# Transformer layer with adaptive norms, mixed attention heads and routed experts

A Trainium2 kernel in raw Bass, and a series of changes to it. Each change is traced through the code, then its result is given.

Each engine runs its own instruction stream, and counted semaphores order every hand-over between them. The tensor engine does projections, transposes and matmuls into eight PSUM banks, while the vector and scalar engines evacuate the banks, normalise rows and apply activations. A router assigns four experts per token, and the vector engine turns the ranks into tables for a runtime number of passes. In each pass weights stream through a six-slot ring and are split into high and low parts by the scalar, vector and pool engines. The tensor engine multiplies these parts, the pool engine gathers the token rows by indirect DMA, and the expert outputs are finally gathered back per token.

## The inputs

The reference program's inputs, by name, type and shape:

~~~text
x: float32 [1, 512, 1024]
c: float32 [1, 1024]
norm1_gain: float32 [1, 1024]
norm2_gain: float32 [1, 1024]
ada_w: float32 [1, 1024, 6144]
ada_b: float32 [1, 6144]
w_in: float32 [1, 1024, 2308]
attn_sinks: float32 [1, 8]
forget_bias: float32 [1, 4]
mix_out_gain: float32 [1, 1024]
w_out: float32 [1, 1024, 1024]
router_w: float32 [1, 1024, 32]
router_b: float32 [1, 32]
expert_w_gate_up: float32 [1, 32, 1024, 2048]
expert_b_gate_up: float32 [1, 32, 2048]
expert_w_down: float32 [1, 32, 1024, 1024]
expert_b_down: float32 [1, 32, 1024]
final_gain: float32 [1024]
~~~

## The kernel

This version passes the check below. Parts that the changes do not touch are left out, as marked.

~~~python
from contextlib import ExitStack
import concourse.bass as bass
from concourse import mybir
F32 = mybir.dt.float32
F32R = mybir.dt.float32r
I32 = mybir.dt.int32
U32 = mybir.dt.uint32
ALU = mybir.AluOpType
ACT = mybir.ActivationFunctionType
AX = mybir.AxisListType
P = 128
SEQ, D = 512, 1024
NT, NK = SEQ // P, D // P
HD = 64
CW = 512
SWA_Q, SWA_KV, FOX, SB = 8, 2, 4, 4
HEADS = SWA_Q + FOX + SB
NE, TOPK = 32, 4
MAX_PASSES = NE + (SEQ * TOPK - NE) // P
NP_TAB = MAX_PASSES + 1
AB = 3
LIMIT, ALPHA, EPS = 7.0, 1.702, 1e-5
NEG = -1e30
QSCALE = HD ** -0.5
SLOTS = 6
KQ = 2
SPLITS = 8
GU_CHUNKS, DN_CHUNKS = 2 * D // CW, D // CW
CHUNKS = GU_CHUNKS + DN_CHUNKS
UPC = NK // KQ
UNITS = CHUNKS * UPC
POOL_Q = 1
USEMS = 8
UTURNS = UNITS // USEMS
LEAD = 2
C_QA, C_KA, C_VA = 0, 512, 640
C_QF, C_KF, C_VF, C_FL = 768, 1024, 1280, 1536
C_QS, C_KS, C_VS = 1540, 1796, 2052
KB = 1024
def build_program(nc, x, c, norm1_gain, norm2_gain, ada_w, ada_b, w_in, attn_sinks, forget_bias,
                  mix_out_gain, w_out, router_w, router_b, w_gu, b_gu, w_dn, b_dn, final_gain, out):
    ctx = ExitStack()
    with ctx:
        base = (nc.sbuf_base + 31) // 32 * 32
        def at(name, shape, dt, offset):
            return nc.alloc_sbuf_tensor_at(name, shape, dt, offset=base + offset)
        ring = at("ring", [P, SLOTS, NK, CW], F32, 0)
        cursor = [96 * KB]
        def small(name, shape, dt):
            size = 4
            for s in shape[1:]:
                size *= s
            t = at(name, shape, dt, cursor[0])
            cursor[0] += (size + 31) // 32 * 32
            return t
# ... lines 56 to 61 left out
        etab = small("etab", [P, NP_TAB], F32)
        etab_i = small("etab_i", [P, NP_TAB], I32)
        iota_p = small("iota_p", [P, NP_TAB], F32)
        iota_e = small("iota_e", [P, NE], F32)
        ybase = small("ybase", [P, NP_TAB], F32)
        ybase_i = small("ybase_i", [P, NP_TAB], I32)
        warm = small("warm", [P, 8], F32)
        passes_i = small("passes_i", [P, 1], I32)
        my_slot = small("my_slot", [P, NT, TOPK], F32)
        my_slot_i = small("my_slot_i", [P, NT, TOPK], I32)
        gate = small("gate", [P, NT, TOPK], F32)
        ssq = small("ssq", [P, 8], F32)
        rstd = small("rstd", [P, 8], F32)
# ... lines 75 to 154 left out
        m = [R0]
        def moe(name, shape, dt):
            size = 4
            for s in shape[1:]:
                size *= s
            t = at(name, shape, dt, m[0])
            m[0] += size
            return t
        w_hi = moe("w_hi", [P, SPLITS, KQ, CW], F32R)
        w_lo = moe("w_lo", [P, SPLITS, KQ, CW], F32R)
        aT_hi = moe("aT_hi", [P, NK, P], F32R)
        aT_lo = moe("aT_lo", [P, NK, P], F32R)
        glu = moe("glu", [P, 2, CW // 2], F32)
        lin = moe("lin", [P, 2, CW // 2], F32)
        sig = moe("sig", [P, 2, CW // 2], F32)
        prod = moe("prod", [P, 2, CW // 2], F32)
        act_out = moe("act_out", [P, 2, CW // 2], F32)
        y_row = moe("y_row", [P, D], F32)
        assert m[0] == R4, (m[0], R4)
        x_rows = moe("x_rows", [P, D], F32)
        xT_hi = moe("xT_hi", [P, NK, P], F32R)
        xT_lo = moe("xT_lo", [P, NK, P], F32R)
        bgu_hi = moe("bgu_hi", [P, CW], F32R)
        bgu_lo = moe("bgu_lo", [P, CW], F32R)
        pick = moe("pick", [P, NT, P], F32)
        ids = moe("ids", [P, 8], I32)
        pass_slots = moe("pass_slots", [P, P], F32)
        pick_e = moe("pick_e", [P, P], F32R)
        assert base + m[0] <= nc.sbuf_usable_end, (base + m[0], nc.sbuf_usable_end)
        y_tok = ring
        res_f = at("res_f", [P, NT, D], F32, R2)
        gate2_f = at("gate2_f", [P, D], F32, R2 + 16 * KB)
        gain_f = at("gain_f", [P, D], F32, R2 + 20 * KB)
        acc = at("acc", [P, 2, D], F32, R2 + 24 * KB)
        junk_f = at("junk_f", [P, D], F32, R2 + 32 * KB)
        bank = [ctx.enter_context(nc.psum_tensor(f"bank{i}", [P, 512], F32)) for i in range(8)]
        y_dram = nc.dram_tensor("y_slots", [SEQ * TOPK + P, D], F32, kind="Internal").ap()
        h2_dram = nc.dram_tensor("h2_rows", [SEQ, D], F32, kind="Internal").ap()
        res_dram = nc.dram_tensor("residual", [NT, P, D], F32, kind="Internal").ap()
        mod_dram = nc.dram_tensor("mod_row_dram", [1, 4 * D], F32, kind="Internal").ap()
        def sem(name):
            return ctx.enter_context(nc.semaphore(name))
# ... lines 197 to 244 left out
        PROJ = [(0, "T", t * P, qaT[:, t, :], QSCALE) for t in range(4)]
# ... lines 246 to 261 left out
        def ada_chunk(i):
            return [(0, CW, ada_v[:, :, i * CW:(i + 1) * CW])]
        STREAM = [(ada_chunk(i), ada_done, i + 1) for i in range(4)]
# ... lines 265 to 288 left out
        def slot_of(ch):
            return (G0 + ch) % SLOTS
        ADA_STEPS = [(m, k) for m in range(len(ada2_chunk)) for k in range(NK)]
        PER_JOB = -(-len(ADA_STEPS) // (len(PROJ) - 1))
        def ada_chunks_over(j):
            return min((j + 1) * PER_JOB, len(ADA_STEPS)) // NK
        load0 = [loads[slot_of(ch)] + 1 for ch in range(CHUNKS)]
        def expert_chunk(e, ch):
            src, n = (w_gu, ch) if ch < GU_CHUNKS else (w_dn, ch - GU_CHUNKS)
            return src[0, bass.ds(e, 1)].rearrange("a (k p) n -> p (a k) n", p=P)[:, :, n * CW:(n + 1) * CW]
        ATT = [("swa", ch, 0) for ch in range(SEQ // HD)]
# ... lines 300 to 303 left out
        NU = len(ATT)
        N_CONST = 19
        def turns(eng, p):
            return [eng.snap(p * UTURNS + (i + 1)) for i in range(UTURNS + 1)]
        block = ctx.enter_context(nc.Block())
        @block.sync
        def _(sp):
# ... lines 311 to 316 left out
            for ch in range(CHUNKS):
                g = G0 + ch - SLOTS
                sp.wait_ge(STREAM[g][1], STREAM[g][2])
                sp.dma_start(ring[:, slot_of(ch)], expert_chunk(0, ch)).then_inc(ring_loaded[slot_of(ch)], 16)
            sp.wait_ge(tables_ready, 1)
            n_passes = sp.value_load(passes_i[0:1, 0:1], min_val=NE, max_val=MAX_PASSES)
            with sp.Fori(1, n_passes + 1) as p:
# ... lines 324 to 339 left out
        def _(pool):
            g = nc.gpsimd
            g.memset(ident[:], 0.0).then_inc(consts, 1)
            g.memset(ones[:], 1.0).then_inc(consts, 1)
            g.memset(tri_incl[:], 1.0).then_inc(consts, 1)
            g.memset(tri_strict[:], 1.0).then_inc(consts, 1)
            g.memset(low_strict[:], 1.0).then_inc(consts, 1)
            g.memset(causal_add[:], 0.0).then_inc(consts, 1)
            pool.wait_ge(consts, 6)
            for t, cols, base_v, cm, step, keep, fill in (
                    (ident, P, 0, 1, -1, ALU.not_equal, 1.0),
# ... lines 351 to 354 left out
                g.affine_select(out=t[:, 0:cols], in_=t[:, 0:cols], pattern=[[step, cols]], compare_op=keep,
                                fill=fill, base=base_v, channel_multiplier=cm).then_inc(consts, 1)
            pool.wait_ge(consts, 11)
            for h in range(2):
                g.iota(alibi[64 * h:64 * h + 64, 3, :], [[-1, P]], base=HD, channel_multiplier=1,
                       allow_small_or_imprecise_dtypes=True).then_inc(consts, 1)
                pool.wait_ge(consts, 12 + h)
            g.iota(tok_id[:], [[P, NT]], base=0, channel_multiplier=1,
                   allow_small_or_imprecise_dtypes=True).then_inc(consts, 1)
            g.iota(slot_iota[:], [[1, P]], base=0, channel_multiplier=0,
                   allow_small_or_imprecise_dtypes=True).then_inc(consts, 1)
            for h in range(4):
                pool.wait_ge(consts, 15 + h)
                g.iota(expert_of_row[32 * h:32 * h + 32, :], [[0, P]], base=0, channel_multiplier=1,
                       allow_small_or_imprecise_dtypes=True).then_inc(consts, 1)
            pool.wait_ge(consts, N_CONST)
            g.iota(iota_e[:], [[1, NE]], base=0, channel_multiplier=0,
                   allow_small_or_imprecise_dtypes=True).then_inc(consts, 1)
            g.iota(iota_p[:], [[1, NP_TAB]], base=0, channel_multiplier=0,
                   allow_small_or_imprecise_dtypes=True).then_inc(consts, 1)
            def fetch_tokens():
                g.indirect_dma_start(
                    out=x_rows[:], out_offset=None, in_=h2_dram, in_offset=bass.IndirectOffsetOnAxis(ap=ids[:, 0:1], axis=0),
                    bounds_check=SEQ - 1, oob_is_err=True).then_inc(x_rows_got, 16)
            def split_low(j):
                ch, q = divmod(j, UPC)
                g.tensor_tensor(w_lo[:, j % SPLITS], ring[:, slot_of(ch), KQ * q:KQ * q + KQ, :],
                                w_hi[:, j % SPLITS].bitcast(F32), ALU.subtract).then_inc(split_lo[j % USEMS], 1)
            pool.wait_ge(h2_stored, 16 * NT)
            pool.wait_ge(ids_ready, 1)
            fetch_tokens()
            pool.wait_ge(tables_ready, 1)
            for ch in range(LEAD):
                pool.wait_ge(split_hi[ch * UPC + POOL_Q], 1)
                split_low(ch * UPC + POOL_Q)
            n_passes = pool.value_load(passes_i[0:1, 0:1], min_val=NE, max_val=MAX_PASSES)
            with pool.Fori(0, n_passes) as p:
                p1, p2 = pool.snap(p + 1), pool.snap(p + 2)
                nth = [pool.snap(p * GU_CHUNKS + (ch + 1)) for ch in range(GU_CHUNKS)]
                turn = turns(pool, p)
                for step in range(1, CHUNKS + 1):
                    ch = step - 1
                    if ch < GU_CHUNKS:
                        pool.wait_ge(lin_ready[ch], p2 if ch >= 2 else p1)
                        g.tensor_tensor(prod[:, ch % 2], glu[:, ch % 2], lin[:, ch % 2], ALU.mult).then_inc(prod_ready, 1)
                        pool.wait_ge(prod_ready, nth[ch])
                        pool.wait_ge(sig_ready, nth[ch])
                        pool.wait_ge(at_done[(ch + 2) % 4], p1)
                        if ch == 1:
                            pool.wait_ge(xt_done, p1)
                            pool.wait_ge(ids_ready, p2)
                        g.tensor_tensor(act_out[:, ch % 2], prod[:, ch % 2], sig[:, ch % 2], ALU.mult).then_inc(act_ready[ch], 1)
                        if ch == 1:
                            fetch_tokens()
                    j = (step + LEAD - 1) * UPC + POOL_Q
                    pool.wait_ge(split_hi[j % USEMS], turn[j // USEMS])
                    split_low(j % UNITS)
            pool.wait_ge(experts_over, 1)
            for n in range(NT):
                for k in range(TOPK):
                    g.indirect_dma_start(
                        out=ring[:, n].rearrange("p a b -> p (a b)")[:, k * D:(k + 1) * D], out_offset=None,
                        in_=y_dram[0:SEQ * TOPK, :], in_offset=bass.IndirectOffsetOnAxis(ap=my_slot_i[:, n, k:k + 1], axis=0),
                        bounds_check=SEQ * TOPK - 1, oob_is_err=True).then_inc(y_got[n], 16)
        @block.scalar
        def _(sc):
            a = nc.scalar
            chain = [0]
            def link(ins):
                chain[0] += 1
                ins.then_inc(act_chain, 1)
                sc.wait_ge(act_chain, chain[0])
            sc.dma_start(c_col[:, 0, :], c.rearrange("a (k p) -> p (a k)", p=P), allow_slow_non_contiguous=True).then_inc(c_in, 16)
            xv = x[0].rearrange("(n p) d -> p n d", p=P)
            sc.dma_start(x_in[:], xv).then_inc(x_got, 16)
            sc.dma_start(gain[:], norm1_gain.broadcast_to([P, D])).then_inc(gain_got, 16)
            sc.dma_start(mod1[:], ada_b[:, 0:2 * D].broadcast_to([P, 2 * D])).then_inc(mod1_bias, 16)
            sc.dma_start(neg_sink[0:64, :], attn_sinks[:, 0:4].broadcast_to([64, 4])).then_inc(small_got, 16)
            sc.dma_start(neg_sink[64:128, :], attn_sinks[:, 4:8].broadcast_to([64, 4])).then_inc(small_got, 16)
            sc.dma_start(fbias[:], forget_bias.broadcast_to([P, FOX])).then_inc(small_got, 16)
            sc.wait_ge(c_in, 16)
            a.activation(c_col[:, 1, :], c_col[:, 0, :], ACT.Sigmoid).then_inc(c_sig, 1)
# ... lines 437 to 463 left out
            def transposed(u):
                kind, n, _ = ATT[u]
                rows = HD if (kind, n) == ("swa", 0) else P
                cols = SEQ if kind == "swa" else (n + 1) * P
                sc.wait_ge(pt_done, u + 1)
                if u >= AB:
                    sc.wait_ge(pv_done, u - AB + 1)
                a.copy(probT[0:rows, u % AB, 0:cols], bank[3 + u % 2][0:rows, 0:cols]).then_inc(pt_read, 1)
            def outputs(u):
                kind, n, h = ATT[u]
                if kind == "swa" and n % 2 == 1:
                    sc.wait_ge(pv_done, u + 1)
                    a.copy(o[:, n // 2, 0:512], bank[5 + (n // 2) % 2][:]).then_inc(o_read_a, 1)
                if kind == "sb" and h == SB - 1:
                    sc.wait_ge(pv_done, u + 1)
                    a.copy(o[:, n, 768:1024], bank[7 - n % 2][:, 0:256]).then_inc(o_read_a, 1)
# ... lines 480 to 510 left out
            sc.wait_ge(row_stored, 16 * len(ada2_chunk))
            sc.dma_start(mod2[:], mod_dram.broadcast_to([P, 4 * D])).then_inc(late_got, 16)
            sc.dma_start(rw[:], router_w[0].rearrange("(k p) e -> p k e", p=P)).then_inc(late_got, 16)
            sc.dma_start(rb[:], router_b.broadcast_to([P, NE])).then_inc(late_got, 16)
            sc.dma_start(head_gain[:], mix_out_gain.rearrange("a (k p) -> p (a k)", p=P), allow_slow_non_contiguous=True).then_inc(late_got, 16)
            sc.dma_start(gain2[:], norm2_gain.broadcast_to([P, D])).then_inc(late_got, 16)
            sc.dma_start(resid[:], xv).then_inc(x_again, 16)
            sc.dma_start(bdn[:], b_dn[0]).then_inc(bdn_got, 16)
            for n in range(4):
                sc.dma_start(bgu[32 * n:32 * n + 32, :], b_gu[0, :, n * CW:(n + 1) * CW]).then_inc(bgu_got, 16)
            sc.wait_ge(hss_ready, NT)
            a.activation(hss[:], hss[:], ACT.Sqrt).then_inc(hstd_ready, 1)
            def h2_out(n):
                sc.wait_ge(h2_ready, n + 1)
                sc.dma_start(h2_dram[n * P:(n + 1) * P, :], h2_row[:, n]).then_inc(h2_stored, 16)
                for half in range(2):
                    sc.wait_ge(h2t_done, 2 * n + half + 1)
                    a.copy(h2T[:, 4 * half:4 * half + 4, n * P:(n + 1) * P],
                           bank[4 + 2 * (n % 2) + half][:].rearrange("p (k t) -> p k t", k=4)).then_inc(h2t_read, 1)
            for n in range(NT):
                sc.wait_ge(x2_ready, n + 1)
                if n >= 1:
                    sc.wait_ge(ssq_ready, NT + n)
                a.activation(osq[:], resid[:, n], ACT.Square, accum_out=ssq[:, n:n + 1]).then_inc(ssq_ready, 1)
                sc.wait_ge(var_ready, 2 + n)
                a.activation(rstd[:, n:n + 1], ssq[:, 4 + n:5 + n], ACT.Sqrt).then_inc(std_ready, 1)
# ... lines 537 to 542 left out
            def split_high(j):
                ch, q = divmod(j, UPC)
                a.copy(w_hi[:, j % SPLITS], ring[:, slot_of(ch), KQ * q:KQ * q + KQ, :]).then_inc(split_hi[j % USEMS], 1)
            def tokens_high(value):
                sc.wait_ge(xt_done, value)
                a.copy(xT_hi[:, 0:4], bank[6][:].rearrange("p (k t) -> p k t", k=4))
                a.copy(xT_hi[:, 4:8], bank[7][:].rearrange("p (k t) -> p k t", k=4)).then_inc(xt_hi_ready, 1)
            def act_high(ch, p1, p2):
                sc.wait_ge(at_done[ch], p2 if ch >= 2 else p1)
                half = bank[4 + ch % 2][:, 0:256].rearrange("p (k t) -> p k t", k=2)
                a.copy(aT_hi[:, 2 * ch:2 * ch + 2], half).then_inc(at_hi_ready[ch], 1)
# ... lines 554 to 556 left out
            sc.wait_ge(h2_stored, 16 * NT)
            sc.wait_ge(router_done, 1)
            sc.wait_ge(ring_loaded[slot_of(0)], 16 * load0[0])
            for j in range(UPC):
                split_high(j)
            tokens_high(1)
            sc.wait_ge(resid_ready, 2 * NT)
            sc.wait_ge(bgu_ready, 1)
            sc.dma_start(res_dram.rearrange("n p d -> p n d"), resid[:]).then_inc(res_stored, 16)
            sc.wait_ge(ring_loaded[slot_of(1)], 16 * load0[1])
            for j in range(UPC, LEAD * UPC):
# ... lines 568 to 623 left out
        def _(ve):
            v = nc.vector
            chain = [0]
            def link(ins):
                chain[0] += 1
                ins.then_inc(dve_chain, 1)
                ve.wait_ge(dve_chain, chain[0])
            def wide(ap, n, m):
                return ap.unsqueeze(2).broadcast_to([P, n, m])
            ve.wait_ge(c_sig, 1)
            link(v.tensor_tensor(c_col[:, 2, :], c_col[:, 0, :], c_col[:, 1, :], ALU.mult))
            v.tensor_copy(c_rep[:], wide(c_col[:, 2, :], NK, P)).then_inc(c_ready, 1)
            ve.wait_ge(consts, N_CONST)
            link(v.scalar_tensor_tensor(alibi[:, 3, :], alibi[:, 3, :], -1.0, alibi[:, 3, :], ALU.mult, ALU.max))
# ... lines 638 to 676 left out
            def ada_row(m):
                ve.wait_ge(sum_done, m + 1)
                ve.wait_ge(bias_got[m % 2], 16 * (m // 2 + 1))
                v.tensor_tensor(mod_row[:, m % 2], bank[2 + m % 2][0:1, :], mod_row[:, m % 2], ALU.add).then_inc(row_ready, 1)
            for j, (i, kind, cols, dst, scale) in enumerate(PROJ):
# ... lines 682 to 692 left out
                if (i, kind) == (2, "V") and cols[2] == [3 * P]:
                    ve.wait_ge(proj_read, j + 1)
                    v.tensor_tensor(flog[:], flog[:], fbias[:].unsqueeze(1).broadcast_to([P, NT, FOX]), ALU.add).then_inc(fz_ready, 1)
                if j >= 2:
                    for m in range(ada_chunks_over(j - 3), ada_chunks_over(j - 2)):
# ... lines 698 to 712 left out
            def swa_normalize(u):
                n, b = ATT[u][1], u % AB
                first = HD if n == 0 else 0
                ve.wait_ge(exp_ready, 5 * (u + 1))
                link(v.tensor_tensor(lrow[:, n, :], lrow[:, n, :], sinkd[:, n, :], ALU.add))
                link(v.reciprocal(lrow[:, n, :], lrow[:, n, :]))
                if u >= AB:
                    ve.wait_ge(pt_done, u - AB + 1)
                v.tensor_tensor(prob[:, b].rearrange("p (t j) -> p t j", t=4)[:, :, first:],
                                soft[:, b].rearrange("p (t j) -> p t j", t=4)[:, :, first:],
                                wide(lrow[:, n, :], 4, P - first), ALU.mult).then_inc(swa_ready, 1)
            def fox_outputs(u):
                kind, n, h = ATT[u]
                if kind == "fox" and h == FOX - 1:
                    ve.wait_ge(pv_done, u + 1)
                    link(v.reciprocal(lfox[:, n, :], lfox[:, n, :]))
                    v.tensor_tensor(o[:, n, 512:768].rearrange("p (h d) -> p h d", h=FOX),
                                    bank[7 - n % 2][:, 0:256].rearrange("p (h d) -> p h d", h=FOX),
                                    wide(lfox[:, n, :], FOX, HD), ALU.mult).then_inc(o_read_v, 1)
# ... lines 732 to 782 left out
            for n in range(NT):
                for half in range(2):
                    ve.wait_ge(ot_done, 2 * n + half + 1)
                    v.tensor_tensor(oT[:, 4 * half:4 * half + 4, n * P:(n + 1) * P],
                                    bank[4 + 2 * (n % 2) + half][:].rearrange("p (k t) -> p k t", k=4),
                                    wide(head_gain[:, 4 * half:4 * half + 4], 4, P), ALU.mult).then_inc(ot_read, 1)
            ve.wait_ge(x_again, 16)
            for n in range(NT):
                for half in range(2):
                    cs = slice(half * CW, (half + 1) * CW)
                    ve.wait_ge(mix_done, 2 * n + half + 1)
                    v.tensor_tensor(mixt[:], bank[(2 * n + half) % 4][:], gate1[:, cs], ALU.mult).then_inc(mix_read, 1)
                    ve.wait_ge(mix_read, 2 * n + half + 1)
                    add = v.tensor_tensor(resid[:, n, cs], resid[:, n, cs], mixt[:], ALU.add)
                    if half:
# ... lines 798 to 804 left out
                link(v.scalar_tensor_tensor(h2_row[:, n], resid[:, n], rstd[:, n:n + 1], scale2, ALU.mult, ALU.mult))
                v.tensor_tensor(h2_row[:, n], h2_row[:, n], shift2, ALU.add).then_inc(h2_ready, 1)
            def make_pick(dest_col):
                v.tensor_tensor(pick[:], pass_slots[:].unsqueeze(1).broadcast_to([P, NT, P]),
                                dest_col.broadcast_to([P, NT, P]), ALU.is_equal).then_inc(pick_ready, 1)
            def token_ids(value):
                ve.wait_ge(ids_done, value)
                v.tensor_copy(ids[:, 0:1], bank[7][:, 0:1]).then_inc(ids_ready, 1)
            ve.wait_ge(bgu_got, 64)
            odd = bgu[:].rearrange("p (f two) -> p f two", two=2)[:, :, 1]
            link(v.tensor_scalar(odd, odd, 1.0, None, ALU.add))
            link(v.tensor_copy(bgu_hi[:], bgu[:]))
            v.tensor_tensor(bgu_lo[:], bgu[:], bgu_hi[:].bitcast(F32), ALU.subtract).then_inc(bgu_ready, 1)
            ve.wait_ge(bdn_got, 16)
            v.tensor_tensor(bdn[:], bdn[:], gate2[0:NE, :], ALU.mult).then_inc(bdn_ready, 1)
            ve.wait_ge(router_done, 1)
            link(v.tensor_tensor(logit[:], bank[0][:, 0:NT * NE].rearrange("p (n e) -> p n e", n=NT),
                                 rb[:].unsqueeze(1).broadcast_to([P, NT, NE]), ALU.add))
# ... lines 823 to 825 left out
            link(v.tensor_copy(topf[:], topi[:, :, 0:TOPK]))
            v.tensor_tensor(gate[:], top[:, :, 0:TOPK], top[:, :, 0:1].broadcast_to([P, NT, TOPK]), ALU.subtract).then_inc(gate_z, 1)
            ve.wait_ge(consts, N_CONST + 2)
            for n in range(NT):
# ... lines 830 to 847 left out
            link(v.tensor_tensor(dest[:], start[:].unsqueeze(1).broadcast_to([P, NT, NE]),
                                 bank[1][:, 0:NT * NE].rearrange("p (n e) -> p n e", n=NT), ALU.add))
            link(v.scalar_tensor_tensor(dest[:], dest[:], 1.0, mask[:], ALU.add, ALU.mult))
            link(v.tensor_scalar(dest[:], dest[:], -1.0, None, ALU.add))
            link(v.tensor_copy(pass_slots[:], slot_iota[:]))
            make_pick(dest[:, :, 0:1])
            ve.wait_ge(gt_done, 1)
            v.tensor_copy(gT[:].rearrange("e n t -> e (n t)"), bank[3][0:NE, :]).then_inc(gt_read, 1)
            for n in range(NT):
                link(v.tensor_tensor(hot_w[:, n], hot[:, n], dest[:, n, :].unsqueeze(1).broadcast_to([P, TOPK, NE]), ALU.mult))
            link(v.tensor_reduce(my_slot[:], hot_w[:], AX.X, ALU.add))
            token_ids(1)
            link(v.tensor_copy(my_slot_i[:], my_slot[:]))
            link(v.tensor_tensor(pcmp[:], pend[:].unsqueeze(1).broadcast_to([P, NP_TAB, NE]), wide(iota_p[:], NP_TAB, NE), ALU.is_le))
            link(v.tensor_reduce(etab[:], pcmp[:], AX.X, ALU.add))
            link(v.tensor_scalar(etab[:], etab[:], float(NE - 1), None, ALU.min))
            link(v.tensor_copy(etab_i[:], etab[:]))
            link(v.scalar_tensor_tensor(from_pass[:], pstart[:], -float(P), start[:], ALU.mult, ALU.add))
            link(v.tensor_tensor(pcmp[:], iota_e[:].unsqueeze(1).broadcast_to([P, NP_TAB, NE]), wide(etab[:], NP_TAB, NE), ALU.is_equal))
            link(v.tensor_tensor(pcmp[:], pcmp[:], from_pass[:].unsqueeze(1).broadcast_to([P, NP_TAB, NE]), ALU.mult))
            link(v.tensor_reduce(ybase[:], pcmp[:], AX.X, ALU.add))
            link(v.scalar_tensor_tensor(ybase[:], iota_p[:], float(P), ybase[:], ALU.mult, ALU.add))
            link(v.tensor_copy(ybase_i[:], ybase[:]))
            v.tensor_copy(passes_i[:], pend[:, NE - 1:NE]).then_inc(tables_ready, 1)
            for n in range(NT):
                for half in range(2):
                    i = 2 * n + half
                    cs = slice(half * CW, (half + 1) * CW)
                    ve.wait_ge(gb_done, i + 1)
                    v.tensor_tensor(resid[:, n, cs], resid[:, n, cs], bank[i % 6][:], ALU.add).then_inc(resid_ready, 1)
            def split_low(j):
                ch, q = divmod(j, UPC)
                v.tensor_tensor(w_lo[:, j % SPLITS], ring[:, slot_of(ch), KQ * q:KQ * q + KQ, :],
                                w_hi[:, j % SPLITS].bitcast(F32), ALU.subtract).then_inc(split_lo[j % USEMS], 1)
            def tokens_low(value):
                ve.wait_ge(xt_hi_ready, value)
                for half in range(2):
                    low = v.tensor_tensor(xT_lo[:, 4 * half:4 * half + 4], bank[6 + half][:].rearrange("p (k t) -> p k t", k=4),
                                          xT_hi[:, 4 * half:4 * half + 4].bitcast(F32), ALU.subtract)
                low.then_inc(xt_lo_ready, 1)
            def act_low(ch, p1):
                ve.wait_ge(at_hi_ready[ch], p1)
                half = bank[4 + ch % 2][:, 0:256].rearrange("p (k t) -> p k t", k=2)
                v.tensor_tensor(aT_lo[:, 2 * ch:2 * ch + 2], half, aT_hi[:, 2 * ch:2 * ch + 2].bitcast(F32),
                                ALU.subtract).then_inc(at_lo_ready[ch], 1)
# ... lines 893 to 899 left out
            for ch in (2, 3):
                ve.sem_inc(at_lo_ready[ch], 1)
            v.tensor_scalar(pick_e[:], expert_of_row[:], 0.0, None, ALU.is_equal).then_inc(pick_e_ready, 1)
            tokens_low(1)
            for j in range(LEAD * UPC):
                if j % UPC != POOL_Q:
                    ve.wait_ge(split_hi[j], 1)
                    split_low(j)
            ve.wait_ge(res_stored, 16)
            with ve.Fori(0, n_passes) as p:
                p1, p2 = ve.snap(p + 1), ve.snap(p + 2)
                turn = turns(ve, p)
                e_next = ve.value_load(etab_i[0:1, bass.ds(p1, 1)], min_val=0, max_val=NE - 1)
                ve.wait_ge(ids_done, p1)
                v.tensor_scalar(pass_slots[:], slot_iota[:], ybase[:, bass.ds(p1, 1)], None, ALU.add).then_inc(pick_step, 1)
                ve.wait_ge(pick_step, p1)
                make_pick(dest[:, :, bass.ds(e_next, 1)])
                for ch in range(1, CHUNKS + 1):
# ... lines 918 to 936 left out
                    if ch == GU_CHUNKS:
                        v.tensor_scalar(pick_e[:], expert_of_row[:], etab[:, bass.ds(p1, 1)], None, ALU.is_equal).then_inc(pick_e_ready, 1)
            ve.wait_ge(fin_got, 48)
            for n in range(NT):
# ... lines 941 to 959 left out
        def _(pe):
            t = nc.tensor
            def ada(g, i):
                pe.wait_ge(ring_loaded[g % SLOTS], ring_value[g])
                for k in range(NK):
                    mm = t.matmul(bank[i % 2][:], c_rep[:, k, :], ring[:, g % SLOTS, k, :], start=(k == 0), stop=(k == NK - 1))
                mm.then_inc(ada_done, 1)
# ... lines 967 to 982 left out
            def ada_sum(m):
                pe.wait_ge(acc_ready, m + 1)
                if m >= 2:
                    pe.wait_ge(row_ready, m - 1)
                t.matmul(bank[2 + m % 2][0:1, :], ones[:, 0:1], ada_acc[:, m % 2], start=True, stop=True).then_inc(sum_done, 1)
            for j, (i, kind, cols, dst, scale) in enumerate(PROJ):
                g = proj_chunk[i]
# ... lines 990 to 1106 left out
            for n in range(NT):
                pe.wait_ge(o_norm, n + 1)
                for half in range(2):
                    if n >= 2:
                        pe.wait_ge(ot_read, 2 * (n - 2) + half + 1)
                    for k in range(4):
                        kk = 4 * half + k
                        mm = t.transpose(bank[4 + 2 * (n % 2) + half][:, k * P:(k + 1) * P], o[:, n, kk * P:(kk + 1) * P], ident[:])
                    mm.then_inc(ot_done, 1)
            def h2_transposed(n):
                pe.wait_ge(h2_ready, n + 1)
                for half in range(2):
                    if n >= 2:
                        pe.wait_ge(h2t_read, 2 * (n - 2) + half + 1)
                    for k in range(4):
                        kk = 4 * half + k
                        mm = t.transpose(bank[4 + 2 * (n % 2) + half][:, k * P:(k + 1) * P], h2_row[:, n, kk * P:(kk + 1) * P], ident[:])
                    mm.then_inc(h2t_done, 1)
            def router(n):
                pe.wait_ge(h2t_read, 2 * n + 2)
                if n == 0:
                    pe.wait_ge(mix_read, 2 * NT - 3)
                for k in range(NK):
                    mm = t.matmul(bank[0][:, n * NE:(n + 1) * NE], h2T[:, k, n * P:(n + 1) * P], rw[:, k, :],
                                  start=(k == 0), stop=(k == NK - 1))
                if n == NT - 1:
                    mm.then_inc(router_done, 1)
            for n in range(NT):
                pe.wait_ge(ot_read, 2 * n + 2 if n < NT - 1 else 2 * NT)
                for half in range(2):
                    g, i = OUT0 + half, 2 * n + half
                    pe.wait_ge(ring_loaded[g % SLOTS], ring_value[g])
                    if i >= 4:
                        pe.wait_ge(mix_read, i - 3)
                    for k in range(NK):
                        mm = t.matmul(bank[i % 4][:], oT[:, k, n * P:(n + 1) * P], ring[:, g % SLOTS, k, :],
                                      start=(k == 0), stop=(k == NK - 1))
                    mm.then_inc(mix_done, 1)
            for n in range(NT):
                h2_transposed(n)
                if n >= 1:
                    router(n - 1)
            router(NT - 1)
            pe.wait_ge(mask_ready, 1)
            for n in range(NT):
                for j in range(n + 1):
                    if n == 0:
                        pe.wait_ge(mix_read, 2 * NT)
                    t.matmul(bank[1][:, n * NE:(n + 1) * NE], ones[:] if j < n else tri_strict[:], mask[:, j, :],
                             start=(j == 0), stop=(j == n))
            for n in range(NT):
                mm = t.matmul(bank[2][:, 0:NE], ones[:], mask[:, n, :], start=(n == 0), stop=(n == NT - 1))
            mm.then_inc(rank_done, 1)
            pe.wait_ge(gates_ready, 1)
            for n in range(NT):
                mm = t.transpose(bank[3][0:NE, n * P:(n + 1) * P], gates_e[:, n, :], ident[:])
            mm.then_inc(gt_done, 1)
            def token_numbers():
                for n in range(NT):
                    mm = t.matmul(bank[7][:, 0:1], pick[:, n, :], tok_id[:, n:n + 1], start=(n == 0), stop=(n == NT - 1))
                mm.then_inc(ids_done, 1)
            def transpose_tokens():
                for k in range(NK):
                    mm = t.transpose(bank[6 + k // 4][:, (k % 4) * P:(k % 4 + 1) * P], x_rows[:, k * P:(k + 1) * P], ident[:])
                mm.then_inc(xt_done, 1)
            def unit(dst, hi, lo, j, turn, first):
                pe.wait_ge(split_lo[j % USEMS], turn[j // USEMS])
                ch, q = divmod(j, UPC)
                for kk in range(KQ):
                    k = KQ * q + kk
                    w1, w2 = w_hi[:, j % SPLITS, kk, :], w_lo[:, j % SPLITS, kk, :]
                    t.matmul(dst[:], hi[:, k, :], w1, start=(first and k == 0), stop=False)
                    t.matmul(dst[:], hi[:, k, :], w2, start=False, stop=False)
                    mm = t.matmul(dst[:], lo[:, k, :], w1, start=False, stop=(k == NK - 1))
                mm.then_inc(unit_used[j % USEMS], 1)
            def act_transpose(ch, value):
                pe.wait_ge(act_ready[ch], value)
                pe.wait_ge(at_lo_ready[(ch + 2) % 4], pass_value[0])
                for m in range(2):
                    mm = t.transpose(bank[4 + ch % 2][:, m * P:(m + 1) * P],
                                     act_out[:, ch % 2, m * P:(m + 1) * P], ident[:])
                mm.then_inc(at_done[ch], 1)
            for ch in (2, 3):
                pe.sem_inc(at_done[ch], 1)
            pe.wait_ge(pick_ready, 1)
            token_numbers()
            def gated_bias(i):
                n, half = divmod(i, 2)
                if i >= 6:
                    pe.wait_ge(resid_ready, i - 5)
                t.matmul(bank[i % 6][:], gT[:, n, :], bdn[:, half * CW:(half + 1) * CW], start=True, stop=True).then_inc(gb_done, 1)
            pe.wait_ge(gt_read, 1)
            pe.wait_ge(bdn_ready, 1)
            for i in range(6):
                gated_bias(i)
            pe.wait_ge(ids_ready, 1)
            pe.wait_ge(x_rows_got, 16)
            transpose_tokens()
            pe.wait_ge(bgu_ready, 1)
            for i in range(6, 2 * NT):
                gated_bias(i)
            pe.wait_ge(resid_ready, 2 * NT)
            n_passes = pe.value_load(passes_i[0:1, 0:1], min_val=NE, max_val=MAX_PASSES)
            pass_value = [None]
            with pe.Fori(0, n_passes) as p:
                p1, p2 = pe.snap(p + 1), pe.snap(p + 2)
                turn = turns(pe, p)
                pass_value[0] = p1
                rows_got = pe.snap(p * 16 + 32)
                pe.wait_ge(xt_lo_ready, p1)
                pe.wait_ge(pick_e_ready, p1)
                for ch in range(GU_CHUNKS):
                    dst = bank[ch % 2]
                    rows = slice(NE * ch, NE * ch + NE)
                    pe.wait_ge(lin_ready[(ch + 2) % 4], p1)
                    t.matmul(dst[:], pick_e[rows, :], bgu_hi[rows, :], start=True, stop=False)
                    t.matmul(dst[:], pick_e[rows, :], bgu_lo[rows, :], start=False, stop=False)
                    for q in range(UPC):
                        unit(dst, xT_hi, xT_lo, ch * UPC + q, turn, False)
                        if ch >= 1 and q == 1:
                            act_transpose(ch - 1, p2 if ch - 1 >= 2 else p1)
                        if ch == 0 and q == 3:
                            pe.wait_ge(pick_ready, p2)
                            token_numbers()
                for hf in range(DN_CHUNKS):
                    pe.wait_ge(y_ready[hf], p1)
                    for q in range(UPC):
# ... lines 1234 to 1238 left out
                        if hf == 0 and q == 3:
                            pe.wait_ge(ids_ready, p2)
                            pe.wait_ge(x_rows_got, rows_got)
                            transpose_tokens()
_INS = ['x', 'c', 'norm1_gain', 'norm2_gain', 'ada_w', 'ada_b', 'w_in', 'attn_sinks', 'forget_bias', 'mix_out_gain',
        'w_out', 'router_w', 'router_b', 'expert_w_gate_up', 'expert_b_gate_up', 'expert_w_down', 'expert_b_down',
        'final_gain']
def kernel(**inputs):
# ... lines 1247 to 1252 left out
    for name in _INS:
        a = _np.ascontiguousarray(inputs[name])
        arrays[f"in_{name}_dram"] = a
        args.append(nc.dram_tensor(f"in_{name}_dram", a.shape, _mybir.dt.from_np(a.dtype), kind="ExternalInput").ap())
    args.append(nc.dram_tensor("out_0_dram", (1, SEQ, D), _mybir.dt.float32, kind="ExternalOutput").ap())
# ... lines 1258 to 1261 left out
~~~

## The check

Each version is built for the chip and then run in the instruction-level simulator with its race detector on. The run must end, and the outputs must be finite and agree with the reference within bounds. A version can fail by a data race (a PSUM bank conflict among them), a semaphore race, a deadlock, NaN or inf, wrong values, a read of memory that it has not written, or a refusal by the build. The simulator fills memory that was never written with NaN and refuses most reads of bytes that still belong to an earlier tile.

## Change 1, to the kernel above

~~~diff
--- before.py
+++ after.py
@@ -1113,26 +1113,8 @@
                         kk = 4 * half + k
                         mm = t.transpose(bank[4 + 2 * (n % 2) + half][:, k * P:(k + 1) * P], o[:, n, kk * P:(kk + 1) * P], ident[:])
                     mm.then_inc(ot_done, 1)
-            def h2_transposed(n):
-                pe.wait_ge(h2_ready, n + 1)
-                for half in range(2):
-                    if n >= 2:
-                        pe.wait_ge(h2t_read, 2 * (n - 2) + half + 1)
-                    for k in range(4):
-                        kk = 4 * half + k
-                        mm = t.transpose(bank[4 + 2 * (n % 2) + half][:, k * P:(k + 1) * P], h2_row[:, n, kk * P:(kk + 1) * P], ident[:])
-                    mm.then_inc(h2t_done, 1)
-            def router(n):
-                pe.wait_ge(h2t_read, 2 * n + 2)
-                if n == 0:
-                    pe.wait_ge(mix_read, 2 * NT - 3)
-                for k in range(NK):
-                    mm = t.matmul(bank[0][:, n * NE:(n + 1) * NE], h2T[:, k, n * P:(n + 1) * P], rw[:, k, :],
-                                  start=(k == 0), stop=(k == NK - 1))
-                if n == NT - 1:
-                    mm.then_inc(router_done, 1)
-            for n in range(NT):
-                pe.wait_ge(ot_read, 2 * n + 2 if n < NT - 1 else 2 * NT)
+            for n in range(NT):
+                pe.wait_ge(ot_read, 2 * n + 2)
                 for half in range(2):
                     g, i = OUT0 + half, 2 * n + half
                     pe.wait_ge(ring_loaded[g % SLOTS], ring_value[g])
@@ -1142,16 +1124,26 @@
                         mm = t.matmul(bank[i % 4][:], oT[:, k, n * P:(n + 1) * P], ring[:, g % SLOTS, k, :],
                                       start=(k == 0), stop=(k == NK - 1))
                     mm.then_inc(mix_done, 1)
-            for n in range(NT):
-                h2_transposed(n)
-                if n >= 1:
-                    router(n - 1)
-            router(NT - 1)
+            pe.wait_ge(ot_read, 2 * NT)
+            for n in range(NT):
+                pe.wait_ge(h2_ready, n + 1)
+                for half in range(2):
+                    if n >= 2:
+                        pe.wait_ge(h2t_read, 2 * (n - 2) + half + 1)
+                    for k in range(4):
+                        kk = 4 * half + k
+                        mm = t.transpose(bank[4 + 2 * (n % 2) + half][:, k * P:(k + 1) * P], h2_row[:, n, kk * P:(kk + 1) * P], ident[:])
+                    mm.then_inc(h2t_done, 1)
+            pe.wait_ge(mix_read, 2 * NT)
+            pe.wait_ge(h2t_read, 2 * NT)
+            for n in range(NT):
+                for k in range(NK):
+                    mm = t.matmul(bank[0][:, n * NE:(n + 1) * NE], h2T[:, k, n * P:(n + 1) * P], rw[:, k, :],
+                                  start=(k == 0), stop=(k == NK - 1))
+            mm.then_inc(router_done, 1)
             pe.wait_ge(mask_ready, 1)
             for n in range(NT):
                 for j in range(n + 1):
-                    if n == 0:
-                        pe.wait_ge(mix_read, 2 * NT)
                     t.matmul(bank[1][:, n * NE:(n + 1) * NE], ones[:] if j < n else tri_strict[:], mask[:, j, :],
                              start=(j == 0), stop=(j == n))
             for n in range(NT):
~~~

The change inlines `h2_transposed` and `router`, running all transposes of `h2_row` before all router matmuls, and moves the full `mix_read` wait ahead of those matmuls. Two things are to be checked: whether every `h2_ready` and `h2t_read` value awaited by the transposes can arrive before any router matmul runs, and whether `bank[0]` and `bank[1]` are written only after their mix products have been read.

`h2_ready` rises once per row on the vector queue, and `h2t_read` rises twice per row in `h2_out`, after `h2_ready` and `h2t_done`. In the version it starts from, of the `router` calls only `router(NT - 1)` raises a semaphore, `router_done`, and it stands behind all four `h2_transposed` calls. `router(0)` to `router(2)` signal nobody, so delaying them withholds neither count. Rows 2 and 3 await `h2t_read` 1 to 4, the reads of rows 0 and 1, whose transposes are already issued. Banks 4 to 7 are free of `o` transposes once `ot_read` is 8.

Mix product `i` goes to `bank[i % 4]`, so `bank[0]` holds products 0 and 4 and `bank[1]` holds 1 and 5. Each vector read raises `mix_read`, 8 in all, in a loop that precedes `ve.wait_ge(router_done, 1)`. `pe.wait_ge(mix_read, 2 * NT)` asks for 8 before the first router matmul, and the writes of `bank[1]` follow on the same queue. `pe.wait_ge(h2t_read, 2 * NT)` covers all of `h2T`, and the last router matmul still raises `router_done`.

Verdict: it passes the check.

Result: the version passed the check.

## Change 2, to the kernel above

~~~diff
--- before.py
+++ after.py
@@ -856,7 +856,6 @@
             for n in range(NT):
                 link(v.tensor_tensor(hot_w[:, n], hot[:, n], dest[:, n, :].unsqueeze(1).broadcast_to([P, TOPK, NE]), ALU.mult))
             link(v.tensor_reduce(my_slot[:], hot_w[:], AX.X, ALU.add))
-            token_ids(1)
             link(v.tensor_copy(my_slot_i[:], my_slot[:]))
             link(v.tensor_tensor(pcmp[:], pend[:].unsqueeze(1).broadcast_to([P, NP_TAB, NE]), wide(iota_p[:], NP_TAB, NE), ALU.is_le))
             link(v.tensor_reduce(etab[:], pcmp[:], AX.X, ALU.add))
@@ -869,16 +868,28 @@
             link(v.scalar_tensor_tensor(ybase[:], iota_p[:], float(P), ybase[:], ALU.mult, ALU.add))
             link(v.tensor_copy(ybase_i[:], ybase[:]))
             v.tensor_copy(passes_i[:], pend[:, NE - 1:NE]).then_inc(tables_ready, 1)
+            ve.wait_ge(gt_done, 1)
+            v.tensor_copy(gT[:].rearrange("e n t -> e (n t)"), bank[3][0:NE, :]).then_inc(gt_read, 1)
             for n in range(NT):
                 for half in range(2):
                     i = 2 * n + half
                     cs = slice(half * CW, (half + 1) * CW)
                     ve.wait_ge(gb_done, i + 1)
-                    v.tensor_tensor(resid[:, n, cs], resid[:, n, cs], bank[i % 6][:], ALU.add).then_inc(resid_ready, 1)
+                    if i >= 1:
+                        ve.wait_ge(resid_ready, i)
+                    v.tensor_tensor(mixt[:], bank[4 + i % 4][:], gate2[:, cs], ALU.mult).then_inc(gb_read, 1)
+                    ve.wait_ge(gb_read, i + 1)
+                    v.tensor_tensor(resid[:, n, cs], resid[:, n, cs], mixt[:], ALU.add).then_inc(resid_ready, 1)
             def split_low(j):
                 ch, q = divmod(j, UPC)
                 v.tensor_tensor(w_lo[:, j % SPLITS], ring[:, slot_of(ch), KQ * q:KQ * q + KQ, :],
                                 w_hi[:, j % SPLITS].bitcast(F32), ALU.subtract).then_inc(split_lo[j % USEMS], 1)
+            def make_pick(dest_col):
+                v.tensor_tensor(pick[:], pass_slots[:].unsqueeze(1).broadcast_to([P, NT, P]),
+                                dest_col.broadcast_to([P, NT, P]), ALU.is_equal).then_inc(pick_ready, 1)
+            def token_ids(value):
+                ve.wait_ge(ids_done, value)
+                v.tensor_copy(ids[:, 0:1], bank[7][:, 0:1]).then_inc(ids_ready, 1)
             def tokens_low(value):
                 ve.wait_ge(xt_hi_ready, value)
                 for half in range(2):
@@ -1223,7 +1234,7 @@
                     t.matmul(dst[:], pick_e[rows, :], bgu_lo[rows, :], start=False, stop=False)
                     for q in range(UPC):
                         unit(dst, xT_hi, xT_lo, ch * UPC + q, turn, False)
-                        if ch >= 1 and q == 1:
+                        if ch >= 1 and q == 2:
                             act_transpose(ch - 1, p2 if ch - 1 >= 2 else p1)
                         if ch == 0 and q == 3:
                             pe.wait_ge(pick_ready, p2)
~~~

The change removes `token_ids(1)`, repeats the `gT` copy, rewrites the vector side of the bias addition, redefines two helpers and moves `act_transpose` to `q == 2`. Two things are to be checked: whether `ids_ready` reaches 1 before the first `fetch_tokens` needs it, and whether the bank read for each `i` is the one that `gated_bias(i)` wrote.

`token_ids` carries `.then_inc(ids_ready, 1)`, and the diff deletes the call `token_ids(1)`. The tensor queue issues `gated_bias(0)` to `gated_bias(5)` and then waits at `pe.wait_ge(ids_ready, 1)`, while the vector's bias loop needs `gb_done` 7 at `i = 6`, so the two would block each other. `gated_bias(i)` writes `bank[i % 6]`, but the vector reads `bank[4 + i % 4]`: bank 0 against bank 4 for `i = 0`. Both are faults, and the vector queue meets both in the bias loop, which stands behind the repeated `gT` copy.

The first `gT` copy, after `make_pick(dest[:, :, 0:1])`, already raises `gt_read` to 1. That lets the tensor engine start the products, since `bdn_ready` is raised earlier on the vector queue, and `gated_bias(3)` writes all partitions of `bank[3]`. The repeated copy waits only for `gt_done` 1, a count reached before the first copy. It reads `bank[3][0:NE, :]`, partitions 0 to 31, unordered against that write. The Trainium skill's PSUM page calls two engines in one bank and quadrant at once a collision, so the run meets this first.

Verdict: it fails with a data race.

Result: the version failed with a data race.

~~~text
PsumBankConflict: PSUM bank conflict (core 0): DVE READ(bank3) and the earlier PE WRITE(bank3) both use PSUM bank 3, partitions 0-31, and nothing orders them: the earlier instruction is PE instruction #860 and engine DVE is only synchronized with PE instructions through #852. Two engines may not access one 2048-byte PSUM bank within the same 32-partition quadrant at the same time, reads included and whether or not their bytes overlap (here partitions 0-127 on PE and 0-31 on DVE): the bank is one single-ported RAM per partition and the hardware does not arbitrate. On trn2 the NEFF runs to completion and NRT reports TRAINIUM_NC_ERROR_TYPE_PSUM_COLLISION (NRT_EXEC_COMPLETED_WITH_ERR, code 1004), a colliding read can return corrupted data and a colliding Activation or DVE write is mostly dropped; measured for every pairing of a PE write, an Activation read or write and a DVE read or write in one block, clean across quadrants and across banks. Order the two with a semaphore wait, or put them on different banks. (neuron-cc's scheduler fences such pairs, in a pass concourse does not run; Tile serializes the accesses to each PSUM bank.)
[cut]
~~~

## Change 3, to the kernel above

~~~diff
--- before.py
+++ after.py
@@ -869,12 +869,14 @@
             link(v.scalar_tensor_tensor(ybase[:], iota_p[:], float(P), ybase[:], ALU.mult, ALU.add))
             link(v.tensor_copy(ybase_i[:], ybase[:]))
             v.tensor_copy(passes_i[:], pend[:, NE - 1:NE]).then_inc(tables_ready, 1)
+            ve.wait_ge(gt_done, 1)
+            v.tensor_copy(gT[:].rearrange("e n t -> e (n t)"), bank[3][0:NE, :]).then_inc(gt_read, 1)
             for n in range(NT):
                 for half in range(2):
                     i = 2 * n + half
                     cs = slice(half * CW, (half + 1) * CW)
                     ve.wait_ge(gb_done, i + 1)
-                    v.tensor_tensor(resid[:, n, cs], resid[:, n, cs], bank[i % 6][:], ALU.add).then_inc(resid_ready, 1)
+                    v.tensor_tensor(resid[:, n, cs], resid[:, n, cs], bank[(4, 5, 0, 1)[i % 4]][:], ALU.add).then_inc(resid_ready, 1)
             def split_low(j):
                 ch, q = divmod(j, UPC)
                 v.tensor_tensor(w_lo[:, j % SPLITS], ring[:, slot_of(ch), KQ * q:KQ * q + KQ, :],
@@ -1223,7 +1225,7 @@
                     t.matmul(dst[:], pick_e[rows, :], bgu_lo[rows, :], start=False, stop=False)
                     for q in range(UPC):
                         unit(dst, xT_hi, xT_lo, ch * UPC + q, turn, False)
-                        if ch >= 1 and q == 1:
+                        if ch >= 1 and q == 2:
                             act_transpose(ch - 1, p2 if ch - 1 >= 2 else p1)
                         if ch == 0 and q == 3:
                             pe.wait_ge(pick_ready, p2)
~~~

The change adds a second copy of `bank[3]` into `gT` after `tables_ready`, reads the bias products from banks 4, 5, 0 and 1 in turn, and moves `act_transpose` to `q == 2`. Two things are to be checked: whether the second `gT` copy is ordered against the matmuls that write `bank[3]` and read `gT`, and whether each bank read holds the product of `gated_bias(i)`.

The first `gT` copy still stands after `make_pick(dest[:, :, 0:1])`; it waits for `gt_done` 1 and raises `gt_read` to 1. The tensor engine then passes `pe.wait_ge(gt_read, 1)` and `pe.wait_ge(bdn_ready, 1)`, a count raised earlier on the vector queue, and issues `gated_bias(0)` to `gated_bias(5)` with no wait between them. Number 3 writes all partitions of `bank[3]`, and all six read `gT`. The second copy waits for `gt_done` 1 again, a count already reached. `token_ids(1)` has synchronised the vector with `token_numbers`, but the products come after that on the tensor queue. So the vector reads `bank[3]`, partitions 0 to 31, and rewrites `gT` with nothing ordering it against those matmuls. The Trainium skill's PSUM page names a read and a matmul write in one bank and quadrant at once as a collision.

`gated_bias(i)` fills banks 0, 1, 2, 3, 4, 5, 0, 1, while the vector reads 4, 5, 0, 1, 4, 5, 0, 1. The first four reads take the wrong bank, a second fault. These reads stand behind the second copy on the vector queue, so the conflict on `bank[3]` is met first.

Verdict: it fails with a data race.

Result: the version failed with a data race.

~~~text
PsumBankConflict: PSUM bank conflict (core 0): DVE READ(bank3) and the earlier PE WRITE(bank3) both use PSUM bank 3, partitions 0-31, and nothing orders them: the earlier instruction is PE instruction #860 and engine DVE is only synchronized with PE instructions through #856. Two engines may not access one 2048-byte PSUM bank within the same 32-partition quadrant at the same time, reads included and whether or not their bytes overlap (here partitions 0-127 on PE and 0-31 on DVE): the bank is one single-ported RAM per partition and the hardware does not arbitrate. On trn2 the NEFF runs to completion and NRT reports TRAINIUM_NC_ERROR_TYPE_PSUM_COLLISION (NRT_EXEC_COMPLETED_WITH_ERR, code 1004), a colliding read can return corrupted data and a colliding Activation or DVE write is mostly dropped; measured for every pairing of a PE write, an Activation read or write and a DVE read or write in one block, clean across quadrants and across banks. Order the two with a semaphore wait, or put them on different banks. (neuron-cc's scheduler fences such pairs, in a pass concourse does not run; Tile serializes the accesses to each PSUM bank.)
[cut]
~~~
